# A change to a kernel

A Trainium2 kernel in raw Bass for eight cores. Each change is traced through the code before it is run; then its result is given, and at the end why.

## The inputs

From the reference program:

~~~python
D_MODEL = 1024
BATCH = 4
SEQ = 4096
DEPTH = 1
HEAD_DIM = 64
HEADS_PER_GROUP = 8
DILATION_GROUPS = ((128, 1), (512, 4), (2048, 16))
N_GROUPS = len(DILATION_GROUPS)
ATTN_QKV_WIDTH = N_GROUPS * HEADS_PER_GROUP * HEAD_DIM
ATTN_OUT_WIDTH = HEADS_PER_GROUP * HEAD_DIM
BAND_BLOCK = 128
ROPE_THETA = 10000.0
LRU_WIDTH = 1024
LRU_BLOCKS = 16
LRU_BLOCK_WIDTH = LRU_WIDTH // LRU_BLOCKS
CONV_WIDTH = 4
LRU_C = 8.0
N_BRANCHES = 2
SPLIT_SIZES = (ATTN_QKV_WIDTH, ATTN_QKV_WIDTH, ATTN_QKV_WIDTH, ATTN_OUT_WIDTH,
               LRU_WIDTH, LRU_WIDTH, N_BRANCHES * D_MODEL)
IN_WIDTH = sum(SPLIT_SIZES)
SPLIT_POINTS = [int(v) for v in np.cumsum(SPLIT_SIZES)[:-1]]
DEEPNORM_ALPHA = (2.0 * DEPTH) ** 0.25
DEEPNORM_BETA = (8.0 * DEPTH) ** -0.25
LN_EPS = 1e-5
NEG_INF = -1e30
def setup_inputs(seed: int = 0) -> dict:
    key = jax.random.key(seed)
    ks = jax.random.split(key, 16)
    L, D = DEPTH, D_MODEL
    x = jax.random.normal(ks[0], (BATCH, SEQ, D), jnp.float32)
    w_in = jax.random.normal(ks[1], (L, D, IN_WIDTH), jnp.float32) * D ** -0.5
    v_lo, v_hi = 2 * ATTN_QKV_WIDTH, 3 * ATTN_QKV_WIDTH
    col_scale = jnp.ones((IN_WIDTH,), jnp.float32).at[v_lo:v_hi].set(DEEPNORM_BETA)
    w_in = w_in * col_scale
    b_in = 0.02 * jax.random.normal(ks[2], (L, IN_WIDTH), jnp.float32)
    conv_w = jax.random.normal(ks[3], (L, CONV_WIDTH, LRU_WIDTH), jnp.float32) * CONV_WIDTH ** -0.5
    conv_b = 0.02 * jax.random.normal(ks[4], (L, LRU_WIDTH), jnp.float32)
    lru_wr = jax.random.normal(ks[5], (L, LRU_BLOCKS, LRU_BLOCK_WIDTH, LRU_BLOCK_WIDTH), jnp.float32) * LRU_BLOCK_WIDTH ** -0.5
    lru_br = 0.02 * jax.random.normal(ks[6], (L, LRU_WIDTH), jnp.float32)
    lru_wi = jax.random.normal(ks[7], (L, LRU_BLOCKS, LRU_BLOCK_WIDTH, LRU_BLOCK_WIDTH), jnp.float32) * LRU_BLOCK_WIDTH ** -0.5
    lru_bi = 0.02 * jax.random.normal(ks[8], (L, LRU_WIDTH), jnp.float32)
    a_c = jax.random.uniform(ks[9], (L, LRU_WIDTH), jnp.float32, 0.9, 0.999)
    a0 = a_c ** (1.0 / LRU_C)
    lru_lambda = jnp.log(a0) - jnp.log1p(-a0)
    w_attn_proj = jax.random.normal(ks[10], (L, ATTN_OUT_WIDTH, D), jnp.float32) * ATTN_OUT_WIDTH ** -0.5 * DEEPNORM_BETA
    w_lru_proj = jax.random.normal(ks[11], (L, LRU_WIDTH, D), jnp.float32) * LRU_WIDTH ** -0.5 * DEEPNORM_BETA
    w_out = jax.random.normal(ks[12], (L, D, D), jnp.float32) * D ** -0.5 * DEEPNORM_BETA
    b_out = 0.02 * jax.random.normal(ks[13], (L, D), jnp.float32)
    ln_gain = 1.0 + 0.02 * jax.random.normal(ks[14], (L, D), jnp.float32)
    ln_bias = 0.02 * jax.random.normal(ks[15], (L, D), jnp.float32)
    return {"x": x, "w_in": w_in, "b_in": b_in, "conv_w": conv_w, "conv_b": conv_b,
            "lru_wr": lru_wr, "lru_br": lru_br, "lru_wi": lru_wi, "lru_bi": lru_bi,
            "lru_lambda": lru_lambda, "w_attn_proj": w_attn_proj, "w_lru_proj": w_lru_proj,
            "w_out": w_out, "b_out": b_out, "ln_gain": ln_gain, "ln_bias": ln_bias}
~~~

## The kernel

This version passes the check below. Parts that the changes do not touch are left out, as marked.

~~~python
import contextlib
import numpy as np
import concourse.bass as bass
import concourse.mybir as mybir
from concourse.bass_utils import run_bass_kernel_spmd
F32 = mybir.dt.float32
BF16 = mybir.dt.bfloat16
AF = mybir.ActivationFunctionType
ALU = mybir.AluOpType
NT = 2048
ALPHA = 2.0 ** 0.25
LN_EPS = 1e-5
DILS = (1, 4, 16)
C_BIN, C_CW, C_CB, C_BR, C_BI, C_LAM, C_FLAG, C_ONE, C_MHALF, NCST = 0, 72, 104, 112, 120, 128, 136, 137, 138, 140
D_HBIN, D_HBR, D_HBI, D_HSC, D_SC1, D_FBU, D_TMP, NCST2 = 0, 72, 80, 88, 96, 104, 112, 128
B_ID, B_PM, B_ONES, B_M, B_MH = 0, 128, 256, 320, 576
def gview(ap, d, j):
    if d == 1:
        return ap[:, 512 * j:512 * j + 512]
    if d == 4:
        return ap.rearrange("p (m r) -> p r m", r=4)[:, j, :]
    return ap.rearrange("p (m r) -> p r m", r=16)[:, 4 * j:4 * j + 4, :]
def dstview(buf, d, j):
    if d == 1:
        return buf[:, 512 * j:512 * j + 512]
    if d == 4:
        return buf.rearrange("p (r m) -> p r m", r=4)[:, :, 128 * j:128 * j + 128]
    return buf.rearrange("p (r m) -> p r m", r=16)[:, :, 32 * j:32 * j + 32]
def srcview(flat, d):
    if d == 1:
        return flat
    return flat.rearrange("p (m r) -> p r m", r=d)
def like(flat, ref):
    sh = ref.shape
    if len(sh) == 2:
        return flat
    return flat.rearrange("p (a b) -> p a b", a=sh[1])
GROUP_HALO = {1: 128, 4: 512, 16: 2048}
def kind_tiles(kind, d):
    out = [("m", 512 * j, 512) for j in range(4)]
    if kind in ("k", "v"):
        if d == 16:
            out += [("h", 512 * j, 512) for j in range(4)]
        else:
            out.append(("h", 2048 - GROUP_HALO[d], GROUP_HALO[d]))
    return out
def key_tiles(d):
    return [(s, kt) for s in range(d) for kt in range(-1, 16 // d)]
WORDER = []
# ... lines 50 to 59 left out
def build():
    nc = bass.Bass("TRN2", target_bir_lowering=False)
    dt = lambda name, shape, kind="ExternalInput": nc.dram_tensor(name, shape, F32, kind=kind).ap()
    xT_d = dt("xT", [8, 128, 4096])
    xres_d = dt("xres", [16, 128, 1024])
    win_d = dt("win", [72, 128, 1024])
    cst_d = dt("cst", [128, NCST])
    cb_d = dt("cb", [128, 1024])
    tab_d = dt("tab", [4, 128, 2048])
    bd_d = dt("bd", [2, 128, 1024])
# ... lines 70 to 74 left out
    with contextlib.ExitStack() as st:
        sem = lambda name: st.enter_context(nc.semaphore(name))
        sb = lambda name, shape, dtp: st.enter_context(nc.sbuf_tensor("s_" + name, shape, dtp))
        ps = lambda name, shape, dtp: st.enter_context(nc.psum_tensor(name, shape, dtp))
        XT = sb("XT", [128, 8 * 4096], BF16)
        XTv = XT[:].rearrange("p (k t) -> p k t", k=8)
        AG = sb("AG", [128, 4 * NT], BF16)
        AGv = AG[:].rearrange("p (k t) -> p k t", k=4)
        cst = sb("cst", [128, NCST], F32)
        cst2 = sb("cst2", [128, NCST2], F32)
        CB = sb("CB", [128, 704], BF16)
        wst = [sb("wst%d" % i, [128, 1024], F32) for i in range(2)]
        ARENA_F = 29952
        arena = sb("arena", [128, ARENA_F], F32)
        wbf = [arena[:, ARENA_F - 1536 + 512 * i:ARENA_F - 1024 + 512 * i].bitcast(BF16) for i in range(3)]
        pA = [ps("pA%d" % i, [128, 512], F32) for i in range(2)]
        pB = ps("pB", [128, 512], F32)
        pS = [ps("pS%d" % i, [128, 512], F32) for i in range(2)]
# ... lines 93 to 96 left out
        SBANK = [pS[0], pS[1], pA[0], pA[1]]
        XYSET = [(pX, pY), (pB, pT32)]
        P4 = [pA[0], pA[1], pX, pY]
        class Carver:
            def __init__(self, off=0):
                self.off = off
            def f32(self, n):
                a = arena[:, self.off:self.off + n]
                self.off += n
                assert self.off <= ARENA_F, self.off
                return a
            def bf16(self, n):
                return self.f32(n // 2).bitcast(BF16)
        col = lambda c: cst[:, c:c + 1]
        col2 = lambda c: cst2[:, c:c + 1]
        ident = CB[:, B_ID:B_ID + 128]
        permm = CB[:, B_PM:B_PM + 128]
        ones64 = CB[:, B_ONES:B_ONES + 64]
        maskM = CB[:, B_M:B_M + 256]
        maskH = CB[:, B_MH:B_MH + 128]
        xmain = lambda kc: XTv[:, kc, 2048:4096]
        xhalo = lambda kc: XTv[:, kc, 0:2048]
        cv = Carver()
        tabs = [cv.f32(2048) for _ in range(4)]
        accX = cv.f32(2048)
        accY = cv.f32(2048)
        QTP = [cv.bf16(2048) for _ in range(2)]
        KT = cv.bf16(4096)
        KTm = KT[:, 2048:4096]
        VK = cv.bf16(4096)
# ... lines 127 to 129 left out
        NPS = 6
        PT = [[cv.bf16(256) for _ in range(NPS)] for _ in range(2)]
        sgz = cv.f32(512)
        sgt = cv.f32(512)
        SG = cv.bf16(2048)
        fin = KT.bitcast(F32)
        VTN = cv.bf16(4096)
        cv = Carver()
        HG = cv.bf16(8 * NT)
        HGv = HG.rearrange("p (k t) -> p k t", k=8)
        UO = 8
# ... lines 141 to 152 left out
        BDR = cv.bf16(1024)
        BDI = cv.bf16(1024)
        DG = cv.bf16(4 * 128)
        hinit = cv.f32(2)
        WG = lambda i: XTv[:, i // 2, 1024 * (i % 2):1024 * (i % 2) + 1024]
        WAP = As[0].bitcast(BF16)
        WLP = [Ms[0].bitcast(BF16), ICs[0].bitcast(BF16)]
        WO = [As[1].bitcast(BF16), Ms[1].bitcast(BF16)]
        cv.off = us_mark
        MG1 = cv.bf16(8 * 512)
        MGv = [ICs[1].bitcast(BF16).rearrange("p (k t) -> p k t", k=8), MG1.rearrange("p (k t) -> p k t", k=8)]
        cv.off = ct_mark
        row = [cv.f32(1024) for _ in range(4)]
        bcb = [cv.f32(1024) for _ in range(3)]
        th = [[wst[i][:, 0:512], wst[i][:, 512:1024]] for i in range(2)]
        lnb = sb("lnb", [128, 2 * 24], F32)
        stats = [lnb[:, 24 * i:24 * i + 12] for i in range(2)]
        mv = [lnb[:, 24 * i + 12:24 * i + 24] for i in range(2)]
        YA, YB, OUT = [pX, pS[0]], [pY, pS[1]], [(pB[:, 0:512], pT32)]
        TAIL = [(pB[:, 0:512], pT32), (pA[0][:, 0:512], pA[1][:, 0:512]), (pX[:, 0:512], pY[:, 0:512]), (pS[0][:, 0:512], pS[1][:, 0:512])]
        d_wg = [sem("d_wg%d" % i) for i in range(8)]
        d_wap = sem("d_wap")
        d_wlp = sem("d_wlp")
        d_wo = sem("d_wo")
        AGf = AG[:].bitcast(F32)
        STAGE = [AGf[:, 1024 * i:1024 * i + 1024] for i in range(4)] + [wst[0][:], wst[1][:]]
        d_stage = [sem("d_stage%d" % i) for i in range(len(STAGE))]
        s_cast = {e: sem("s_cast_" + e) for e in ("act", "dve", "pool")}
        LOADS, of_slot, of_cast = [], [[] for _ in STAGE], {"act": 0, "dve": 0, "pool": 0}
        def plan_load(name, dram, dst, slot, eng):
            of_cast[eng] += 1
            LOADS.append((name, dram, dst, slot, eng, of_cast[eng], of_slot[slot][-1] if of_slot[slot] else None,
                          16 * (len(of_slot[slot]) + 1)))
            of_slot[slot].append(len(LOADS) - 1)
        plan_load("cb", cb_d[:, 0:704], CB[:], 4, "act")
        wc = xn = 0
        for j in (2, 3, 0, 1):
            if j == 0:
                for k in range(3):
                    plan_load(("w", k), win_d[WORDER[k]], wbf[k % 3], 4 + wc % 2, "act")
                    wc += 1
            for kc in range(8):
                plan_load(("x", j, kc), xT_d[kc, :, 1024 * j:1024 * j + 1024], XTv[:, kc, 1024 * j:1024 * j + 1024],
                          wc % 6, ("act", "dve", "pool")[xn % 3])
                wc += 1
                xn += 1
        for k in range(3, 56):
            if k == 42:
                plan_load(("bd", 0), bd_d[0], BDR, 4 + wc % 2, "act")
                plan_load(("bd", 1), bd_d[1], BDI, 4 + (wc + 1) % 2, "act")
                wc += 2
            plan_load(("w", k), win_d[WORDER[k]], wbf[k % 3], 4 + wc % 2, "act")
            wc += 1
        AT = {L[0]: i for i, L in enumerate(LOADS)}
        d_cst = sem("d_cst")
        d_tab = sem("d_tab")
        s_const = sem("s_const")
        s_lam = sem("s_lam")
        s_pj = sem("s_pj")
        s_ev = sem("s_ev")
# ... lines 213 to 226 left out
        s_lp = sem("s_lp")
# ... lines 228 to 242 left out
        s_zp = sem("s_zp")
# ... lines 244 to 247 left out
        s_gA = sem("s_gA")
        s_gB = sem("s_gB")
# ... lines 250 to 268 left out
        NCONST = 5
        N_PJ, N_ROPE = 208, 168
        UNITS = [(ch, hf) for ch in range(8) for hf in range(2)]
        NU = len(UNITS)
        NSTEP = 4 * NU + 12
        WDONE = []
# ... lines 275 to 281 left out
        ATT_END = [(s_pj, N_PJ), (s_ev, N_PJ), (s_rope, N_ROPE), (s_S, 552), (s_ex, 552), (s_pv, 192), (s_acc, 96), (s_fin, 12),
                   (s_sg, 16), (s_t1, 120), (s_pm, 120), (s_tr, 72), (s_vk, 72)]
        LRU_END = [(s_lp, 64), (s_u, 64), (s_cv, 64), (s_c, 64), (s_gt, 128), (s_M, 64), (s_sq, 16), (s_ic, 64), (s_h, 64),
                   (s_zp, 32), (s_zt, 32), (s_hg, 32)]
        MRG_END = [(s_thA, 32), (s_thB, 32), (s_m1, 32), (s_m2, 32)]
        USE4, AT4 = [], {}
        seen = {"z": 0, "c": 0, "u": 0}
        for step in range(NSTEP):
# ... lines 290 to 301 left out
        FREE4 = {"z": s_zt, "c": s_c, "u": s_u}
        def sp_program(sp):
            sp.dma_start(out=cst[:], in_=cst_d[:, :]).then_inc(d_cst, 16)
            for name, dram, _, slot, _, _, prev, _ in LOADS:
                if name == ("w", 3):
                    for i in range(4):
                        sp.dma_start(out=tabs[i], in_=tab_d[i]).then_inc(d_tab, 16)
                if name == ("bd", 0):
                    for s_, v_ in ATT_END:
                        sp.wait_ge(s_, v_)
                if prev is not None:
                    sp.wait_ge(s_cast[LOADS[prev][4]], LOADS[prev][5])
                dst = STAGE[slot][:, 0:704] if name == "cb" else STAGE[slot]
                sp.dma_start(out=dst, in_=dram).then_inc(d_stage[slot], 16)
            for s_, v_ in LRU_END:
                sp.wait_ge(s_, v_)
            for tt in range(4):
                sp.dma_start(out=row[tt], in_=xres_d[tt]).then_inc(d_row[tt], 16)
            for i in range(3):
                sp.dma_start(out=bcb[i], in_=bc_d[i]).then_inc(d_bc[i], 16)
            for tt in range(16):
                sp.wait_ge(s_yo, tt + 1)
                sp.dma_start(out=y_d[tt], in_=row[tt % 4]).then_inc(d_y[tt % 4], 16)
                if tt + 4 < 16:
                    sp.wait_ge(d_y[tt % 4], 16 * (tt // 4 + 1))
                    sp.dma_start(out=row[tt % 4], in_=xres_d[tt + 4]).then_inc(d_row[tt % 4], 16)
            for i in range(4):
                sp.wait_ge(d_y[i], 16 * 4)
        def pe_program(pe):
            xt_ready = set()
            def wait_x(lo, hi):
                for j in range(lo // 1024, (hi - 1) // 1024 + 1):
                    if j in xt_ready:
                        continue
                    xt_ready.add(j)
                    top = {}
                    for kc in range(8):
                        L = LOADS[AT[("x", j, kc)]]
                        top[L[4]] = L[5]
                    for e, v in top.items():
                        pe.wait_ge(s_cast[e], v)
            def wait_w(k):
                pe.wait_ge(s_cast["act"], LOADS[AT[("w", k)]][5])
            def mm8(dst, w, mov):
                for kc in range(8):
                    ins = pe.matmul(dst, lhsT=w[:, 128 * kc:128 * kc + 128], rhs=mov(kc), start=(kc == 0), stop=(kc == 7))
                return ins
            n = k = rope = unit = quarter = tr = e0 = pv0 = vk = 0
            pend = None
            def permute(i, cols, at):
                pe.wait_ge(s_ev, at + 1)
                if i:
                    pe.wait_ge(s_t2, i)
                if quarter:
                    pe.wait_ge(s_acc, 2 * quarter)
                pe.matmul(pB[:, 0:cols], lhsT=permm, rhs=kn[i % 2][:, 0:cols], start=True, stop=True).then_inc(s_pm, 1)
            for pair in range(4):
                for kind, g in [("s", 0)] + [(q, g) for g in range(3) for q in "kqv"]:
                    d = DILS[g]
                    nb = 16 // d
                    wait_w(k)
                    for half, c0, cols in kind_tiles(kind, d):
                        mov = xmain if half == "m" else xhalo
                        off = 2048 if half == "m" else 0
                        wait_x(off + c0, off + c0 + cols)
                        if n >= 2:
                            pe.wait_ge(s_ev, n - 1)
                        mm8(pA[n % 2][:, 0:cols], wbf[k % 3], lambda kc: mov(kc)[:, c0:c0 + cols]).then_inc(s_pj, 1)
                        if pend is not None:
                            permute(*pend)
                            pend = None
# ... lines 373 to 379 left out
                    VM, VH = VTN[:, 2048:4096], VTN[:, 0:2048]
# ... lines 381 to 451 left out
            def bank4(use):
                q = AT4[use]
                if q >= 4:
                    kind, i = USE4[q - 4]
                    pe.wait_ge(FREE4[kind], i + 1)
                return P4[q % 4]
            for step in range(NSTEP):
                for _ in range(2):
                    pe.matmul(pS[1][:, 0:512], lhsT=ident, rhs=XTv[:, 0, 2048:2560], start=True, stop=True)
                t = step - 3
                if 0 <= t < 4 * NU:
                    ch = UNITS[t // 4][0]
                    if t == 0:
                        pe.wait_ge(s_cast["act"], LOADS[AT[("bd", 1)]][5])
                    pe.wait_ge(s_c, t + 1)
                    if t:
                        pe.wait_ge(s_th, t)
                    pe.matmul(pB[:, 0:512], lhsT=BDR[:, 128 * ch:128 * ch + 128], rhs=Ct[t % 3][:], start=True, stop=True).then_inc(s_gt, 1)
                    if t:
                        pe.wait_ge(s_ti, t)
                    pe.matmul(pS[0][:, 0:512], lhsT=BDI[:, 128 * ch:128 * ch + 128], rhs=Ct[t % 3][:], start=True, stop=True).then_inc(s_gt, 1)
                for v in range(NU):
                    j = step - (4 * v + 7)
                    if 0 <= j < 4 and UNITS[v][1] == 1:
                        ch = UNITS[v][0]
                        kz = 55 if ch == 7 else 42 + 2 * ch
                        if j == 0:
                            wait_w(kz)
                        bank = bank4(("z", zi))
                        mm8(bank[:, 0:512], wbf[kz % 3], lambda kc: xmain(kc)[:, 512 * j:512 * j + 512]).then_inc(s_zp, 1)
                        zi += 1
                t = step - 1
                if 0 <= t < 4 * NU:
# ... lines 485 to 495 left out
                if t < 4 * NU:
# ... lines 497 to 499 left out
                    if j == 0 and hf == 0:
                        wait_w(ku)
                    bank = bank4(("u", t))
                    lo = 2048 * hf + 512 * j
                    mm8(bank[:, 0:512], wbf[ku % 3], lambda kc: XTv[:, kc, lo:lo + 512]).then_inc(s_lp, 1)
            def output(tt, banks, freed):
                for hf in range(2):
                    pe.wait_ge(s_mg, 8 * (tt // 4) + 8)
                    if tt == 0:
                        pe.wait_ge(d_wo, 16 * 8)
                    if freed:
                        pe.wait_ge(s_ysum, freed)
                    for kc in range(8):
                        ins = pe.matmul(banks[hf], lhsT=MGv[(tt // 4) % 2][:, kc, 128 * (tt % 4):128 * (tt % 4) + 128],
                                        rhs=WO[kc // 4][:, 1024 * (kc % 4) + 512 * hf:1024 * (kc % 4) + 512 * hf + 512],
                                        start=(kc == 0), stop=(kc == 7))
                    ins.then_inc(s_o, 1)
# ... lines 517 to 522 left out
            for j in range(4):
                sl = slice(512 * j, 512 * j + 512)
                for dc in range(8):
                    if j == 0:
                        pe.wait_ge(d_wg[dc], 32)
                    if t:
                        pe.wait_ge(s_thA, t)
                    mm8(pA[0][:, 0:512], WG(2 * dc), lambda kc: xmain(kc)[:, sl]).then_inc(s_gA, 1)
                    if t:
                        pe.wait_ge(s_thB, t)
                    mm8(pA[1][:, 0:512], WG(2 * dc + 1), lambda kc: xmain(kc)[:, sl]).then_inc(s_gB, 1)
                    if t >= 2:
                        pe.wait_ge(s_m1, t - 1)
                    if t == 0:
# ... lines 537 to 555 left out
            for s_, v_ in MRG_END:
                pe.wait_ge(s_, v_)
            for i in range(4):
                output(12 + i, TAIL[i], 24 if i == 0 else 0)
        def act_program(act):
            def cast(name):
                _, _, dst, slot, _, _, _, landed = LOADS[AT[name]]
                act.wait_ge(d_stage[slot], landed)
                src = STAGE[slot][:, 0:704] if name == "cb" else STAGE[slot]
                act.activation(out=dst, in_=src, func=AF.Identity).then_inc(s_cast["act"], 1)
            def cast_w(k):
                s_, v_ = WDONE[k - 3]
                act.wait_ge(s_, v_)
                cast(("w", k))
            for L in LOADS[:AT[("w", 3)]]:
                if L[4] == "act":
                    cast(L[0])
            act.wait_ge(d_cst, 16)
            act.activation(out=cst2[:, D_TMP:D_TMP + 8], in_=cst[:, C_LAM:C_LAM + 8], func=AF.Exp, scale=-1.0).then_inc(s_lam, 1)
            act.wait_ge(s_lam, 1)
            act.activation(out=cst2[:, D_TMP + 8:D_TMP + 16], in_=cst2[:, D_TMP:D_TMP + 8], func=AF.Ln, bias=col(C_ONE),
# ... lines 577 to 579 left out
            for pair in range(4):
                for kind, g in [("s", 0)] + [(q, g) for g in range(3) for q in "kqv"]:
                    d = DILS[g]
                    nb = 16 // d
                    c = WORDER[k]
                    if k >= 1:
                        cast_w(k + 2)
                    for half, c0, cols in kind_tiles(kind, d):
                        act.wait_ge(s_pj, n + 1)
                        src = pA[n % 2][:, 0:cols]
                        if kind == "s":
                            if sg:
                                act.wait_ge(s_sg, sg)
                            act.activation(out=sgz[:], in_=src, func=AF.Identity, bias=col(C_BIN + c), scale=1.0).then_inc(s_sgz, 1)
                            act.activation(out=sgt[:], in_=src, func=AF.Tanh, bias=col2(D_HBIN + c), scale=0.5).then_inc(s_ev, 1)
                            sg += 1
                        elif kind == "v":
# ... lines 597 to 626 left out
                    unit += 1
            for s_, v_ in ATT_END:
                act.wait_ge(s_, v_)
            cast(("bd", 0))
            cast(("bd", 1))
            zi = 0
            for step in range(NSTEP):
                t = step - 3
                if 0 <= t < 4 * NU:
# ... lines 636 to 646 left out
                    if t >= 8:
                        act.wait_ge(s_h, t - 7)
                    act.activation(out=As[hf][:, sl], in_=thr[:], func=AF.Exp, bias=col2(D_HSC + ch), scale=col2(D_HSC + ch)).then_inc(s_A, 1)
                    act.activation(out=Ms[hf][:, sl], in_=thr[:], func=AF.Exp, bias=col2(D_SC1 + ch), scale=col2(D_SC1 + ch)).then_inc(s_M, 1)
                for v in range(NU):
                    ch, hf = UNITS[v]
                    if step == 4 * v + 6:
                        act.wait_ge(s_M, 4 * v + 4)
                        act.activation(out=Ms[hf][:], in_=Ms[hf][:], func=AF.Sqrt, bias=col(C_ONE), scale=-1.0).then_inc(s_sq, 1)
                        if hf == 1 and ch < 7:
                            cast_w(42 + 2 * ch + 1)
                    j = step - (4 * v + 7)
                    if 0 <= j < 4 and hf == 1:
                        c2, zk = 48 + ch, j % 2
                        act.wait_ge(s_zp, zi + 1)
                        bank = P4[AT4[("z", zi)] % 4]
                        if zi >= 2:
                            act.wait_ge(s_hg, zi - 1)
                        act.activation(out=zb[zk][:], in_=bank[:, 0:512], func=AF.Identity, bias=col(C_BIN + c2), scale=1.0).then_inc(s_z, 1)
                        act.activation(out=thb[zk][:], in_=bank[:, 0:512], func=AF.Tanh, bias=col2(D_HBIN + c2), scale=0.5).then_inc(s_zt, 1)
                        zi += 1
                t = step
                if t < 4 * NU and t % 8 == 0 and t:
                    cast_w(39 + 2 * UNITS[t // 4][0] + 1)
            for t in range(32):
                dc = t % 8
                act.wait_ge(s_gA, t + 1)
                if t >= 2:
                    act.wait_ge(s_mg, t - 1)
                act.activation(out=th[0][t % 2], in_=pA[0][:, 0:512], func=AF.Tanh, bias=col2(D_HBIN + 56 + dc), scale=0.5).then_inc(s_thA, 1)
                act.wait_ge(s_gB, t + 1)
                act.activation(out=th[1][t % 2], in_=pA[1][:, 0:512], func=AF.Tanh, bias=col2(D_HBIN + 64 + dc), scale=0.5).then_inc(s_thB, 1)
        def dve_program(dve):
            def cast(name):
                _, _, dst, slot, _, _, _, landed = LOADS[AT[name]]
                dve.wait_ge(d_stage[slot], landed)
                dve.tensor_copy(out=dst, in_=STAGE[slot]).then_inc(s_cast["dve"], 1)
            for L in LOADS[:AT[("w", 3)]]:
                if L[4] == "dve":
                    cast(L[0])
            dve.wait_ge(d_cst, 16)
            ts = lambda lo, hi, src, f: dve.tensor_scalar(out=cst2[:, lo:hi], in0=src, scalar1=f, scalar2=None, op0=ALU.mult)
            ts(D_HBIN, D_HBIN + 72, cst[:, C_BIN:C_BIN + 72], 0.5).then_inc(s_const, 1)
# ... lines 690 to 694 left out
            dve.memset(QTP[0][64:128, :], 0.0).then_inc(s_qz, 1)
            dve.memset(QTP[1][0:64, :], 0.0).then_inc(s_qz, 1)
            dve.wait_ge(s_const, NCONST)
            dve.wait_ge(d_tab, 64)
            rope = unit = adds = sg = tr = pv0 = S0 = acc = fins = 0
            for pair in range(4):
                for kind, g in [("s", 0)] + [(q, g) for g in range(3) for q in "kqv"]:
                    d = DILS[g]
                    nb = 16 // d
                    if kind == "s":
                        for j in range(4):
                            dve.wait_ge(s_ev, 52 * pair + j + 1)
                            dve.wait_ge(s_sgz, sg + 1)
                            if fins:
# ... lines 709 to 712 left out
                    elif kind in ("k", "q"):
                        for half, c0, cols in kind_tiles(kind, d):
# ... lines 715 to 723 left out
                                dsts = [(KT[:, 0:512].rearrange("p (r m) -> p r m", r=4), 0, 128)]
                            else:
                                dsts = [(KT[:, 0:128], 0, 128)]
                            dve.wait_ge(s_pm, rope + 1)
                            if adds:
                                dve.wait_ge(s_rope, adds)
                            dve.tensor_tensor(out=t2[:, 0:cols], in0=pB[:, 0:cols], in1=stab, op=ALU.mult).then_inc(s_t2, 1)
                            dve.wait_ge(s_t1, rope + 1)
                            dve.wait_ge(s_t2, rope + 1)
                            if S0:
                                dve.wait_ge(s_S, S0)
# ... lines 735 to 772 left out
                dve.tensor_tensor(out=fin, in0=fin, in1=accX, op=ALU.mult).then_inc(s_fin, 1)
                dve.wait_ge(s_fin, fins + 2)
                dve.wait_ge(s_sg, sg)
                if pair == 0:
                    for e in ("act", "dve", "pool"):
                        dve.wait_ge(s_cast[e], max(L[5] for L in LOADS[:AT[("w", 3)]] if L[4] == e))
                dve.scalar_tensor_tensor(out=AGv[:, pair, :], in0=fin, scalar=0.5, in1=SG, op0=ALU.mult, op1=ALU.mult).then_inc(s_fin, 1)
                fins += 3
            for s_, v_ in ATT_END:
                dve.wait_ge(s_, v_)
            mains = hinits = tails = 0
            for step in range(NSTEP):
                for v in range(NU):
                    ch, hf = UNITS[v]
# ... lines 787 to 870 left out
            def residual(tt):
                x = row[tt % 4]
                dve.wait_ge(d_row[tt % 4], 16 * (tt // 4 + 1))
                dve.wait_ge(d_bc[0], 16)
                dve.scalar_tensor_tensor(out=x, in0=x, scalar=ALPHA, in1=bcb[0], op0=ALU.mult, op1=ALU.add).then_inc(s_xb, 1)
# ... lines 876 to 891 left out
            def normalise(tt):
                x, m = row[tt % 4], mv[tt % 2]
                dve.wait_ge(s_ysum, 2 * tt + 2)
                dve.wait_ge(s_ag, tt + 1)
                dve.wait_ge(d_bc[1], 16)
                dve.scalar_tensor_tensor(out=x, in0=x, scalar=m[:, 0:1], in1=bcb[1], op0=ALU.subtract, op1=ALU.mult).then_inc(s_yg, 1)
                dve.wait_ge(s_rs, tt + 1)
                dve.wait_ge(s_yg, tt + 1)
                dve.wait_ge(d_bc[2], 16)
                dve.scalar_tensor_tensor(out=x, in0=x, scalar=m[:, 3:4], in1=bcb[2], op0=ALU.mult, op1=ALU.add).then_inc(s_yo, 1)
# ... lines 902 to 928 left out
                if tt < 15:
                    residual(tt + 1)
        def pool_program(pool):
            def cast(name):
                _, _, dst, slot, _, _, _, landed = LOADS[AT[name]]
                pool.wait_ge(d_stage[slot], landed)
                pool.tensor_copy(out=dst, in_=STAGE[slot]).then_inc(s_cast["pool"], 1)
            for L in LOADS[:AT[("w", 3)]]:
                if L[4] == "pool":
                    cast(L[0])
            pool.wait_ge(d_tab, 64)
            rope = n = 0
            for pair in range(4):
                for kind, g in [("s", 0)] + [(q, g) for g in range(3) for q in "kqv"]:
                    d = DILS[g]
                    for half, c0, cols in kind_tiles(kind, d):
                        if kind in ("k", "q"):
                            ctab = tabs[0 if half == "m" else 2][:, c0:c0 + cols]
                            pool.wait_ge(s_ev, n + 1)
                            if rope >= 2:
                                r2 = rope - 1
                                adds = 0
                                for i, q in enumerate(ROPE_ADDS[:r2]):
                                    adds += q
                                pool.wait_ge(s_rope, adds)
                            pool.tensor_tensor(out=t1[rope % 2][:, 0:cols], in0=kn[rope % 2][:, 0:cols], in1=ctab, op=ALU.mult).then_inc(s_t1, 1)
                            rope += 1
                        n += 1
            pool.wait_ge(s_lp, 60)
            for dc in range(8):
                pool.dma_start(out=WG(2 * dc), in_=win_d[56 + dc]).then_inc(d_wg[dc], 16)
                pool.dma_start(out=WG(2 * dc + 1), in_=win_d[64 + dc]).then_inc(d_wg[dc], 16)
            pool.wait_ge(s_h, 60)
            for kc in range(4):
                pool.dma_start(out=WAP[:, 1024 * kc:1024 * kc + 1024], in_=wap_d[kc]).then_inc(d_wap, 16)
            for kc in range(8):
                pool.dma_start(out=WLP[kc // 4][:, 1024 * (kc % 4):1024 * (kc % 4) + 1024], in_=wlp_d[kc]).then_inc(d_wlp, 16)
            pool.wait_ge(s_h, 64)
            for kc in range(8):
                pool.dma_start(out=WO[kc // 4][:, 1024 * (kc % 4):1024 * (kc % 4) + 1024], in_=wo_d[kc]).then_inc(d_wo, 16)
            for tt in range(16):
                m = mv[tt % 2]
                pool.wait_ge(s_ve, tt + 1)
                if tt >= 2:
                    pool.wait_ge(s_yo, tt - 1)
                pool.tensor_tensor(out=m[:, 3:4], in0=m[:, 2:3], in1=col(C_MHALF), op=ALU.pow).then_inc(s_rs, 1)
        ROPE_ADDS = []
# ... lines 976 to 980 left out
            def _(e):
                sp_program(e)
            @block.tensor
            def _(e):
                pe_program(e)
            @block.scalar
            def _(e):
                act_program(e)
            @block.vector
            def _(e):
                dve_program(e)
            @block.gpsimd
            def _(e):
                pool_program(e)
    return nc
def _rope_tables(pos0):
    half = 32
    inv_freq = (10000.0 ** (-np.arange(half, dtype=np.float32) / half)).astype(np.float32)
    pos = np.arange(pos0, pos0 + 2048, dtype=np.float32)
    ang = pos[None, :] * inv_freq[:, None]
    cos = np.cos(ang).astype(np.float32)
    sin = np.sin(ang).astype(np.float32)
    p = np.arange(128)
    i = p % 32
    sign = np.where((p % 64) < 32, -1.0, 1.0).astype(np.float32)
    return cos[i], sin[i] * sign[:, None]
def _consts_bf(flag):
    cb = np.zeros((128, 1024), np.float32)
# ... lines 1009 to 1017 left out
    NEG = -1000.0
    cur = np.where(k <= q, 0.0, NEG).astype(np.float32)
    prev = np.where(k >= q, 0.0, NEG).astype(np.float32)
# ... lines 1021 to 1024 left out
_NC_CACHE = {}
def kernel(x, w_in, b_in, conv_w, conv_b, lru_wr, lru_br, lru_wi, lru_bi, lru_lambda,
# ... lines 1027 to 1029 left out
    W = f(w_in)[0]
    win_l = f(W.reshape(8, 128, 72, 128).transpose(2, 1, 0, 3).reshape(72, 128, 1024))
    colmaj = lambda v, n: f(np.asarray(v, np.float32).reshape(n, 128).T)
    bd = np.zeros((2, 8, 128, 128), np.float32)
    for t, wsrc in enumerate((f(lru_wr)[0], f(lru_wi)[0])):
        for ch in range(8):
# ... lines 1036 to 1045 left out
    for c in range(8):
        b, half = c // 2, c % 2
# ... lines 1048 to 1050 left out
        xT = np.concatenate([xh.T, xm.T], axis=1)
        cst = np.zeros((128, NCST), np.float32)
        cst[:, C_BIN:C_BIN + 72] = colmaj(f(b_in)[0], 72)
        for ch in range(8):
# ... lines 1055 to 1063 left out
        cm, sm = _rope_tables(half * 2048)
        chh, shh = _rope_tables(0)
        in_maps.append({
            "xT": f(xT.reshape(8, 128, 4096)),
            "xres": f(xm.reshape(16, 128, 1024)),
            "win": win_l,
            "cst": cst,
# ... lines 1071 to 1083 left out
        b, half = c // 2, c % 2
# ... lines 1085 to 1087 left out
~~~

## The check

Each version is built for the chip and then run in the instruction-level simulator with its race detector on. The run must end, and the outputs must be finite and agree with the reference within bounds. A version can fail by a data race, a semaphore race, a deadlock, NaN or inf, wrong values, a read of memory that it has not written, or a refusal by the build. The simulator fills memory that was never written with NaN and refuses most reads of bytes that still belong to an earlier tile. The race detector takes semaphore waits and drains, with what follows from them, as order. Queue order serves between TensorE's matmuls and transposes, except in the row-tile case below; on another engine it does not order a compute instruction's write after an earlier compute instruction's read, whatever the distance. It also counts as data races, when nothing orders them, two engines on one PSUM bank and 32-partition quadrant, reads included; two matmuls from different row tiles of one tiling mode into one bank and quadrant; and two Pool instructions in which different Q7 cores both read or both write the same 16 partitions, the cores being counted from each operand's start partition. A wait on an engine's compute instruction covers its earlier compute instructions. Most reads of SBUF or PSUM bytes last written under another tensor's name are refused, padding included.

## Change 1, to the kernel above

~~~diff
--- before.py
+++ after.py
@@ -77,16 +77,17 @@
         sb = lambda name, shape, dtp: st.enter_context(nc.sbuf_tensor("s_" + name, shape, dtp))
         ps = lambda name, shape, dtp: st.enter_context(nc.psum_tensor(name, shape, dtp))
         XT = sb("XT", [128, 8 * 4096], BF16)
-        XTv = XT[:].rearrange("p (k t) -> p k t", k=8)
+        XTv = XT[:].rearrange("p (t k c) -> p t k c", t=8, k=8)
         AG = sb("AG", [128, 4 * NT], BF16)
         AGv = AG[:].rearrange("p (k t) -> p k t", k=4)
         cst = sb("cst", [128, NCST], F32)
         cst2 = sb("cst2", [128, NCST2], F32)
         CB = sb("CB", [128, 704], BF16)
-        wst = [sb("wst%d" % i, [128, 1024], F32) for i in range(2)]
-        ARENA_F = 29952
+        NW = 6
+        wbfs = sb("wbf", [128, NW * 1024], BF16)
+        wbf = [wbfs[:, 1024 * i:1024 * i + 1024] for i in range(NW)]
+        ARENA_F = 28688
         arena = sb("arena", [128, ARENA_F], F32)
-        wbf = [arena[:, ARENA_F - 1536 + 512 * i:ARENA_F - 1024 + 512 * i].bitcast(BF16) for i in range(3)]
         pA = [ps("pA%d" % i, [128, 512], F32) for i in range(2)]
         pB = ps("pB", [128, 512], F32)
         pS = [ps("pS%d" % i, [128, 512], F32) for i in range(2)]
@@ -114,8 +115,7 @@
         ones64 = CB[:, B_ONES:B_ONES + 64]
         maskM = CB[:, B_M:B_M + 256]
         maskH = CB[:, B_MH:B_MH + 128]
-        xmain = lambda kc: XTv[:, kc, 2048:4096]
-        xhalo = lambda kc: XTv[:, kc, 0:2048]
+        xcols = lambda kc, lo, cols: XTv[:, lo // 512, kc, lo % 512:lo % 512 + cols]
         cv = Carver()
         tabs = [cv.f32(2048) for _ in range(4)]
         accX = cv.f32(2048)
@@ -154,7 +154,7 @@
         BDI = cv.bf16(1024)
         DG = cv.bf16(4 * 128)
         hinit = cv.f32(2)
-        WG = lambda i: XTv[:, i // 2, 1024 * (i % 2):1024 * (i % 2) + 1024]
+        WG = lambda i: XT[:, 1024 * i:1024 * i + 1024]
         WAP = As[0].bitcast(BF16)
         WLP = [Ms[0].bitcast(BF16), ICs[0].bitcast(BF16)]
         WO = [As[1].bitcast(BF16), Ms[1].bitcast(BF16)]
@@ -163,8 +163,8 @@
         MGv = [ICs[1].bitcast(BF16).rearrange("p (k t) -> p k t", k=8), MG1.rearrange("p (k t) -> p k t", k=8)]
         cv.off = ct_mark
         row = [cv.f32(1024) for _ in range(4)]
-        bcb = [cv.f32(1024) for _ in range(3)]
-        th = [[wst[i][:, 0:512], wst[i][:, 512:1024]] for i in range(2)]
+        bcb = [cv.f32(1024), cv.f32(1024), wbfs[:, 4096:6144].bitcast(F32)]
+        th = [[wbf[2 * h + i].bitcast(F32) for i in range(2)] for h in range(2)]
         lnb = sb("lnb", [128, 2 * 24], F32)
         stats = [lnb[:, 24 * i:24 * i + 12] for i in range(2)]
         mv = [lnb[:, 24 * i + 12:24 * i + 24] for i in range(2)]
@@ -174,38 +174,14 @@
         d_wap = sem("d_wap")
         d_wlp = sem("d_wlp")
         d_wo = sem("d_wo")
-        AGf = AG[:].bitcast(F32)
-        STAGE = [AGf[:, 1024 * i:1024 * i + 1024] for i in range(4)] + [wst[0][:], wst[1][:]]
-        d_stage = [sem("d_stage%d" % i) for i in range(len(STAGE))]
-        s_cast = {e: sem("s_cast_" + e) for e in ("act", "dve", "pool")}
-        LOADS, of_slot, of_cast = [], [[] for _ in STAGE], {"act": 0, "dve": 0, "pool": 0}
-        def plan_load(name, dram, dst, slot, eng):
-            of_cast[eng] += 1
-            LOADS.append((name, dram, dst, slot, eng, of_cast[eng], of_slot[slot][-1] if of_slot[slot] else None,
-                          16 * (len(of_slot[slot]) + 1)))
-            of_slot[slot].append(len(LOADS) - 1)
-        plan_load("cb", cb_d[:, 0:704], CB[:], 4, "act")
-        wc = xn = 0
-        for j in (2, 3, 0, 1):
-            if j == 0:
-                for k in range(3):
-                    plan_load(("w", k), win_d[WORDER[k]], wbf[k % 3], 4 + wc % 2, "act")
-                    wc += 1
-            for kc in range(8):
-                plan_load(("x", j, kc), xT_d[kc, :, 1024 * j:1024 * j + 1024], XTv[:, kc, 1024 * j:1024 * j + 1024],
-                          wc % 6, ("act", "dve", "pool")[xn % 3])
-                wc += 1
-                xn += 1
-        for k in range(3, 56):
-            if k == 42:
-                plan_load(("bd", 0), bd_d[0], BDR, 4 + wc % 2, "act")
-                plan_load(("bd", 1), bd_d[1], BDI, 4 + (wc + 1) % 2, "act")
-                wc += 2
-            plan_load(("w", k), win_d[WORDER[k]], wbf[k % 3], 4 + wc % 2, "act")
-            wc += 1
-        AT = {L[0]: i for i, L in enumerate(LOADS)}
+        d_cb = sem("d_cb")
+        d_x = [sem("d_x%d" % i) for i in range(8)]
+        d_w = [sem("d_w%d" % i) for i in range(NW)]
+        d_bd = sem("d_bd")
+        XORDER = (4, 5, 6, 7, 3, 2, 1, 0)
         d_cst = sem("d_cst")
         d_tab = sem("d_tab")
+        d_tabh = sem("d_tabh")
         s_const = sem("s_const")
         s_lam = sem("s_lam")
         s_pj = sem("s_pj")
@@ -302,17 +278,11 @@
         FREE4 = {"z": s_zt, "c": s_c, "u": s_u}
         def sp_program(sp):
             sp.dma_start(out=cst[:], in_=cst_d[:, :]).then_inc(d_cst, 16)
-            for name, dram, _, slot, _, _, prev, _ in LOADS:
-                if name == ("w", 3):
-                    for i in range(4):
-                        sp.dma_start(out=tabs[i], in_=tab_d[i]).then_inc(d_tab, 16)
-                if name == ("bd", 0):
-                    for s_, v_ in ATT_END:
-                        sp.wait_ge(s_, v_)
-                if prev is not None:
-                    sp.wait_ge(s_cast[LOADS[prev][4]], LOADS[prev][5])
-                dst = STAGE[slot][:, 0:704] if name == "cb" else STAGE[slot]
-                sp.dma_start(out=dst, in_=dram).then_inc(d_stage[slot], 16)
+            for i in range(2):
+                sp.dma_start(out=tabs[i], in_=tab_d[i]).then_inc(d_tab, 16)
+            sp.wait_ge(d_x[XORDER[3]], 16)
+            for i in range(2, 4):
+                sp.dma_start(out=tabs[i], in_=tab_d[i]).then_inc(d_tabh, 16)
             for s_, v_ in LRU_END:
                 sp.wait_ge(s_, v_)
             for tt in range(4):
@@ -330,18 +300,12 @@
         def pe_program(pe):
             xt_ready = set()
             def wait_x(lo, hi):
-                for j in range(lo // 1024, (hi - 1) // 1024 + 1):
-                    if j in xt_ready:
-                        continue
-                    xt_ready.add(j)
-                    top = {}
-                    for kc in range(8):
-                        L = LOADS[AT[("x", j, kc)]]
-                        top[L[4]] = L[5]
-                    for e, v in top.items():
-                        pe.wait_ge(s_cast[e], v)
+                for j in range(lo // 512, (hi - 1) // 512 + 1):
+                    if j not in xt_ready:
+                        xt_ready.add(j)
+                        pe.wait_ge(d_x[j], 16)
             def wait_w(k):
-                pe.wait_ge(s_cast["act"], LOADS[AT[("w", k)]][5])
+                pe.wait_ge(d_w[k % NW], 16 * (k // NW + 1))
             def mm8(dst, w, mov):
                 for kc in range(8):
                     ins = pe.matmul(dst, lhsT=w[:, 128 * kc:128 * kc + 128], rhs=mov(kc), start=(kc == 0), stop=(kc == 7))
@@ -350,6 +314,8 @@
             pend = None
             def permute(i, cols, at):
                 pe.wait_ge(s_ev, at + 1)
+                if i == 0:
+                    pe.wait_ge(d_cb, 16)
                 if i:
                     pe.wait_ge(s_t2, i)
                 if quarter:
@@ -361,12 +327,11 @@
                     nb = 16 // d
                     wait_w(k)
                     for half, c0, cols in kind_tiles(kind, d):
-                        mov = xmain if half == "m" else xhalo
                         off = 2048 if half == "m" else 0
                         wait_x(off + c0, off + c0 + cols)
                         if n >= 2:
                             pe.wait_ge(s_ev, n - 1)
-                        mm8(pA[n % 2][:, 0:cols], wbf[k % 3], lambda kc: mov(kc)[:, c0:c0 + cols]).then_inc(s_pj, 1)
+                        mm8(pA[n % 2][:, 0:cols], wbf[k % NW], lambda kc: xcols(kc, off + c0, cols)).then_inc(s_pj, 1)
                         if pend is not None:
                             permute(*pend)
                             pend = None
@@ -457,12 +422,12 @@
                 return P4[q % 4]
             for step in range(NSTEP):
                 for _ in range(2):
-                    pe.matmul(pS[1][:, 0:512], lhsT=ident, rhs=XTv[:, 0, 2048:2560], start=True, stop=True)
+                    pe.matmul(pS[1][:, 0:512], lhsT=ident, rhs=XT[:, 16384:16896], start=True, stop=True)
                 t = step - 3
                 if 0 <= t < 4 * NU:
                     ch = UNITS[t // 4][0]
                     if t == 0:
-                        pe.wait_ge(s_cast["act"], LOADS[AT[("bd", 1)]][5])
+                        pe.wait_ge(d_bd, 32)
                     pe.wait_ge(s_c, t + 1)
                     if t:
                         pe.wait_ge(s_th, t)
@@ -478,7 +443,7 @@
                         if j == 0:
                             wait_w(kz)
                         bank = bank4(("z", zi))
-                        mm8(bank[:, 0:512], wbf[kz % 3], lambda kc: xmain(kc)[:, 512 * j:512 * j + 512]).then_inc(s_zp, 1)
+                        mm8(bank[:, 0:512], wbf[kz % NW], lambda kc: xcols(kc, 2048 + 512 * j, 512)).then_inc(s_zp, 1)
                         zi += 1
                 t = step - 1
                 if 0 <= t < 4 * NU:
@@ -501,7 +466,7 @@
                         wait_w(ku)
                     bank = bank4(("u", t))
                     lo = 2048 * hf + 512 * j
-                    mm8(bank[:, 0:512], wbf[ku % 3], lambda kc: XTv[:, kc, lo:lo + 512]).then_inc(s_lp, 1)
+                    mm8(bank[:, 0:512], wbf[ku % NW], lambda kc: xcols(kc, lo, 512)).then_inc(s_lp, 1)
             def output(tt, banks, freed):
                 for hf in range(2):
                     pe.wait_ge(s_mg, 8 * (tt // 4) + 8)
@@ -527,10 +492,10 @@
                         pe.wait_ge(d_wg[dc], 32)
                     if t:
                         pe.wait_ge(s_thA, t)
-                    mm8(pA[0][:, 0:512], WG(2 * dc), lambda kc: xmain(kc)[:, sl]).then_inc(s_gA, 1)
+                    mm8(pA[0][:, 0:512], WG(2 * dc), lambda kc: xcols(kc, 2048 + 512 * j, 512)).then_inc(s_gA, 1)
                     if t:
                         pe.wait_ge(s_thB, t)
-                    mm8(pA[1][:, 0:512], WG(2 * dc + 1), lambda kc: xmain(kc)[:, sl]).then_inc(s_gB, 1)
+                    mm8(pA[1][:, 0:512], WG(2 * dc + 1), lambda kc: xcols(kc, 2048 + 512 * j, 512)).then_inc(s_gB, 1)
                     if t >= 2:
                         pe.wait_ge(s_m1, t - 1)
                     if t == 0:
@@ -558,18 +523,6 @@
             for i in range(4):
                 output(12 + i, TAIL[i], 24 if i == 0 else 0)
         def act_program(act):
-            def cast(name):
-                _, _, dst, slot, _, _, _, landed = LOADS[AT[name]]
-                act.wait_ge(d_stage[slot], landed)
-                src = STAGE[slot][:, 0:704] if name == "cb" else STAGE[slot]
-                act.activation(out=dst, in_=src, func=AF.Identity).then_inc(s_cast["act"], 1)
-            def cast_w(k):
-                s_, v_ = WDONE[k - 3]
-                act.wait_ge(s_, v_)
-                cast(("w", k))
-            for L in LOADS[:AT[("w", 3)]]:
-                if L[4] == "act":
-                    cast(L[0])
             act.wait_ge(d_cst, 16)
             act.activation(out=cst2[:, D_TMP:D_TMP + 8], in_=cst[:, C_LAM:C_LAM + 8], func=AF.Exp, scale=-1.0).then_inc(s_lam, 1)
             act.wait_ge(s_lam, 1)
@@ -582,8 +535,6 @@
                     d = DILS[g]
                     nb = 16 // d
                     c = WORDER[k]
-                    if k >= 1:
-                        cast_w(k + 2)
                     for half, c0, cols in kind_tiles(kind, d):
                         act.wait_ge(s_pj, n + 1)
                         src = pA[n % 2][:, 0:cols]
@@ -627,8 +578,6 @@
                     unit += 1
             for s_, v_ in ATT_END:
                 act.wait_ge(s_, v_)
-            cast(("bd", 0))
-            cast(("bd", 1))
             zi = 0
             for step in range(NSTEP):
                 t = step - 3
@@ -653,8 +602,6 @@
                     if step == 4 * v + 6:
                         act.wait_ge(s_M, 4 * v + 4)
                         act.activation(out=Ms[hf][:], in_=Ms[hf][:], func=AF.Sqrt, bias=col(C_ONE), scale=-1.0).then_inc(s_sq, 1)
-                        if hf == 1 and ch < 7:
-                            cast_w(42 + 2 * ch + 1)
                     j = step - (4 * v + 7)
                     if 0 <= j < 4 and hf == 1:
                         c2, zk = 48 + ch, j % 2
@@ -665,9 +612,6 @@
                         act.activation(out=zb[zk][:], in_=bank[:, 0:512], func=AF.Identity, bias=col(C_BIN + c2), scale=1.0).then_inc(s_z, 1)
                         act.activation(out=thb[zk][:], in_=bank[:, 0:512], func=AF.Tanh, bias=col2(D_HBIN + c2), scale=0.5).then_inc(s_zt, 1)
                         zi += 1
-                t = step
-                if t < 4 * NU and t % 8 == 0 and t:
-                    cast_w(39 + 2 * UNITS[t // 4][0] + 1)
             for t in range(32):
                 dc = t % 8
                 act.wait_ge(s_gA, t + 1)
@@ -677,13 +621,6 @@
                 act.wait_ge(s_gB, t + 1)
                 act.activation(out=th[1][t % 2], in_=pA[1][:, 0:512], func=AF.Tanh, bias=col2(D_HBIN + 64 + dc), scale=0.5).then_inc(s_thB, 1)
         def dve_program(dve):
-            def cast(name):
-                _, _, dst, slot, _, _, _, landed = LOADS[AT[name]]
-                dve.wait_ge(d_stage[slot], landed)
-                dve.tensor_copy(out=dst, in_=STAGE[slot]).then_inc(s_cast["dve"], 1)
-            for L in LOADS[:AT[("w", 3)]]:
-                if L[4] == "dve":
-                    cast(L[0])
             dve.wait_ge(d_cst, 16)
             ts = lambda lo, hi, src, f: dve.tensor_scalar(out=cst2[:, lo:hi], in0=src, scalar1=f, scalar2=None, op0=ALU.mult)
             ts(D_HBIN, D_HBIN + 72, cst[:, C_BIN:C_BIN + 72], 0.5).then_inc(s_const, 1)
@@ -695,7 +632,6 @@
             dve.memset(QTP[0][64:128, :], 0.0).then_inc(s_qz, 1)
             dve.memset(QTP[1][0:64, :], 0.0).then_inc(s_qz, 1)
             dve.wait_ge(s_const, NCONST)
-            dve.wait_ge(d_tab, 64)
             rope = unit = adds = sg = tr = pv0 = S0 = acc = fins = 0
             for pair in range(4):
                 for kind, g in [("s", 0)] + [(q, g) for g in range(3) for q in "kqv"]:
@@ -724,6 +660,7 @@
                                 dsts = [(KT[:, 0:512].rearrange("p (r m) -> p r m", r=4), 0, 128)]
                             else:
                                 dsts = [(KT[:, 0:128], 0, 128)]
+                            dve.wait_ge(*((d_tab, 32) if half == "m" else (d_tabh, 32)))
                             dve.wait_ge(s_pm, rope + 1)
                             if adds:
                                 dve.wait_ge(s_rope, adds)
@@ -773,13 +710,11 @@
                 dve.tensor_tensor(out=fin, in0=fin, in1=accX, op=ALU.mult).then_inc(s_fin, 1)
                 dve.wait_ge(s_fin, fins + 2)
                 dve.wait_ge(s_sg, sg)
-                if pair == 0:
-                    for e in ("act", "dve", "pool"):
-                        dve.wait_ge(s_cast[e], max(L[5] for L in LOADS[:AT[("w", 3)]] if L[4] == e))
                 dve.scalar_tensor_tensor(out=AGv[:, pair, :], in0=fin, scalar=0.5, in1=SG, op0=ALU.mult, op1=ALU.mult).then_inc(s_fin, 1)
                 fins += 3
             for s_, v_ in ATT_END:
                 dve.wait_ge(s_, v_)
+            dve.wait_ge(d_cb, 16)
             mains = hinits = tails = 0
             for step in range(NSTEP):
                 for v in range(NU):
@@ -929,21 +864,28 @@
                 if tt < 15:
                     residual(tt + 1)
         def pool_program(pool):
-            def cast(name):
-                _, _, dst, slot, _, _, _, landed = LOADS[AT[name]]
-                pool.wait_ge(d_stage[slot], landed)
-                pool.tensor_copy(out=dst, in_=STAGE[slot]).then_inc(s_cast["pool"], 1)
-            for L in LOADS[:AT[("w", 3)]]:
-                if L[4] == "pool":
-                    cast(L[0])
-            pool.wait_ge(d_tab, 64)
-            rope = n = 0
+            def load_w(k):
+                if k >= NW:
+                    s_, v_ = WDONE[k - NW]
+                    pool.wait_ge(s_, v_)
+                pool.dma_start(out=wbf[k % NW], in_=win_d[WORDER[k]]).then_inc(d_w[k % NW], 16)
+            for i, t in enumerate(XORDER):
+                if i < NW:
+                    load_w(i)
+                pool.dma_start(out=XT[:, 4096 * t:4096 * t + 4096], in_=xT_d[t]).then_inc(d_x[t], 16)
+                if i == 0:
+                    pool.dma_start(out=CB[:], in_=cb_d[:, 0:704]).then_inc(d_cb, 16)
+            rope = n = k = 0
             for pair in range(4):
                 for kind, g in [("s", 0)] + [(q, g) for g in range(3) for q in "kqv"]:
                     d = DILS[g]
+                    if k >= 3:
+                        load_w(k + 4)
+                    k += 1
                     for half, c0, cols in kind_tiles(kind, d):
                         if kind in ("k", "q"):
                             ctab = tabs[0 if half == "m" else 2][:, c0:c0 + cols]
+                            pool.wait_ge(*((d_tab, 32) if half == "m" else (d_tabh, 32)))
                             pool.wait_ge(s_ev, n + 1)
                             if rope >= 2:
                                 r2 = rope - 1
@@ -954,6 +896,12 @@
                             pool.tensor_tensor(out=t1[rope % 2][:, 0:cols], in0=kn[rope % 2][:, 0:cols], in1=ctab, op=ALU.mult).then_inc(s_t1, 1)
                             rope += 1
                         n += 1
+            for s_, v_ in ATT_END:
+                pool.wait_ge(s_, v_)
+            pool.dma_start(out=BDR, in_=bd_d[0]).then_inc(d_bd, 16)
+            pool.dma_start(out=BDI, in_=bd_d[1]).then_inc(d_bd, 16)
+            for k in range(44, 56):
+                load_w(k)
             pool.wait_ge(s_lp, 60)
             for dc in range(8):
                 pool.dma_start(out=WG(2 * dc), in_=win_d[56 + dc]).then_inc(d_wg[dc], 16)
@@ -1064,7 +1012,7 @@
         cm, sm = _rope_tables(half * 2048)
         chh, shh = _rope_tables(0)
         in_maps.append({
-            "xT": f(xT.reshape(8, 128, 4096)),
+            "xT": f(xT.reshape(8, 128, 8, 512).transpose(2, 1, 0, 3).reshape(8, 128, 4096)),
             "xres": f(xm.reshape(16, 128, 1024)),
             "win": win_l,
             "cst": cst,
~~~

### Trace

1. The diff, hunk by hunk.
- XT becomes tile-major: `XTv` is `p t k c`, 8 tiles of 512 tokens. `wst` goes, a tensor `wbf` of `NW = 6` slots comes, `ARENA_F` falls to 28688.
- `xmain`/`xhalo` become `xcols`.
- `WG(i)` becomes `XT[:, 1024*i:...]`.
- `bcb[2]` and `th` move into `wbfs`.
- The staging plan and `s_cast` go; `d_cb`, `d_x[8]`, `d_w[6]`, `d_bd`, `d_tabh` come.
- SP loads only cst, tabs (split in two) and the tail.
- PE waits and operands use the new names; `permute` gains a `d_cb` wait.
- ACT and DVE lose casts; DVE gains `d_tab`/`d_tabh` and `d_cb` waits.
- Pool issues casting DMAs for weights (through `load_w`), x, CB, BDR and BDI.
- The host permutes `xT`.

2. Space. Printed SBUF bytes per partition are XT 65536, AG 16384, cst 560, cst2 512, CB 1408, wbf 12288, arena 114752, lnb 192: 211632. Usable is about 208 KiB. The old sum was 65536+16384+560+512+1408+8192+119808+192 = 212592, so the new one is 960 smaller. For the arena, the old carved regions had to stay below 29952-1536 = 28416 to avoid the weight slots; 28688 lies above that, and the third carve loses one 1024-float row. Space closes.

3. Layout. `xcols(kc, lo, cols)` takes tile lo//512 at offset lo%512. The narrow halo tile for d=1 has lo=1920: tile 3, offset 384, 128 columns, ending at 512. For d=4 lo=1536 gives tile 3 whole. No slice crosses a tile. The host makes `(kc,p,t,c)` into `(t,p,kc,c)`, then `[8,128,4096]`, matching `XT[:, 4096*t:...]`. The warm-up operand `XT[:, 16384:16896]` is tile 4, kc 0, the old columns 2048:2560. The values agree.

4. Casting DMAs. All fp32-to-bf16 loads leave from Pool. The Trainium skill's DMA page says casting during a DMA belongs to the GpSimd path, so the engine is legal.

5. x and table waits. `wait_x` waits `d_x[j] >= 16` for each touched tile, one DMA per semaphore. Main tables: two DMAs on `d_tab`, awaited at the full 32; halo tables likewise on `d_tabh`. Both readers, DVE and Pool, choose by `half`. CB is first read by PE at `permute` with i = 0, which waits `d_cb`; later PE work follows it. These close on the printed lines.

6. Reuse of XT for `WG`: does a DMA overwrite a tile still being read? `WG` spans 0..16383, tiles 0 to 3, the halo. Pool waits `s_lp >= 60`; u projections 60..63 are hf=1 with lo from 2048, tiles 4 to 7. The halo reads are finished by that wait.

7. Reuse of `wbfs` at the tail. `th` takes slots 0..3, `bcb[2]` slots 4 and 5. The `bcb` DMA follows LRU_END (s_lp 64, s_zp 32), after the last weight reads. `th` is written after `s_gA`, a PE increment later than the LRU matmuls. Same tensor name throughout. Nothing found.

8. Weight loads, counted one by one. The first loop is:
`for i, t in enumerate(XORDER): if i < NW: load_w(i)`
XORDER has 8 entries, so i = 0..5 loads w0..w5 into slots 0..5, each `d_w` reaching 16. The second loop has
`if k >= 3: load_w(k + 4)` then `k += 1`,
with k starting at 0. Trips k = 0, 1, 2 load nothing. Trip k = 3 loads w7, k = 4 loads w8, and the last, k = 39 (4 pairs of 10 kinds), loads w43. The final loop loads 44..55. Is w6 loaded anywhere? The ranges are 0..5, 7..43 and 44..55; the printed program has no other `load_w`, and no other engine increments `d_w`. So w6 is never loaded.

9. Who needs w6? Trip 6 of the PE's attention loop is kind "v", g=1 (order: s, k0, q0, v0, k1, q1, v1). It runs `wait_w(6)`: `pe.wait_ge(d_w[0], 16 * (6 // 6 + 1))`, that is `d_w[0] >= 32`. At that point w0 has brought it to 16. The next load in slot 0 is w12.

10. Can w12 supply the 16 and turn this into wrong values? `load_w(12)` is issued at Pool trip k = 8 and first waits `WDONE[6]`. The lines that fill WDONE are left out, but Pool does not even get that far. At trip 7 (kind "k", g=2) it waits `s_ev >= n+1` for that projection's evacuation. ACT evacuates only after `s_pj` from PE trip 7, and PE sits at trip 6. Trip 6 itself gives Pool no compute work.

Counts: w0 gives 4 tiles; k0 5, q0 4, v0 5; k1 5, q1 4, before v1. So at trip 6 n = 27, and `s_pj` stops at 27. At trip 7 Pool has passed v1's 5 tiles and has n = 32, so it asks `s_ev >= 33`, which needs 33 projections. That cannot occur.

11. Does an earlier load stop first? Trips 3..6 load w7..w10, reusing slots 1..4 after WDONE[1..4], all weights PE finishes before trip 6. w11 at trip 7 awaits WDONE[5], also before it. Those loads can proceed, and the PE waits for w7 onward are never reached. The cycle is therefore PE on `d_w[0]`, Pool on `s_ev`, ACT on `s_pj`; DVE and SP starve behind them.

12. Remaining places. BDR/BDI wait for ATT_END and PE awaits both on `d_bd >= 32`; w44..w55 wait on their own slots. All lie past the stall.

13. Weighing. The missing w6 stops the run on every schedule, because no increment can bring `d_w[0]` to 32 while PE waits. The buffer moves, table waits and reuse of XT showed no earlier fault on printed lines, and the build sums fit. The forecast is a hang in the first pair, at the group-1 v projection.

Verdict before the run: it deadlocks (chance of passing: 2 in 100).

### Result

The version deadlocked.

~~~text
DeadlockException: Deadlock detected!
simulate(): machine quiescent with 5 timeline(s) still parked — deadlock:
  Core 0: PE waits for PL, PL waits for ACT, ACT waits for PE.
  Core 0: PE is stuck at I-714 (EventSemaphore, just before kernel.py:311): d_w0 (Sem120) is 16 and must be >= 32. PL I-16782 (DMACopy, kernel.py:871) would add 16, but comes 32 instructions after I-16750, where PL is stuck; 7 more instructions would add to it.
  Core 0: PL is stuck at I-16750 (EventSemaphore, just before kernel.py:896): s_ev (Sem133) is 27 and must be >= 33. ACT I-9797 (Activation, kernel.py:551) would add 1, but comes 2 instructions after I-9795, where ACT is stuck; 180 more instructions would add to it.
  Core 0: ACT is stuck at I-9795 (EventSemaphore, just before kernel.py:551): s_pj (Sem132) is 27 and must be >= 28. PE I-723 (Matmult, kernel.py:311) would add 1, but comes 9 instructions after I-714, where PE is stuck; 180 more instructions would add to it.
  Core 0: DVE is stuck at I-13144 (EventSemaphore, just before kernel.py:667): s_pm (Sem137) is 17 and must be >= 18. PE I-727 (Matmult, kernel.py:323) would add 1, but comes 13 instructions after I-714, where PE is stuck; 102 more instructions would add to it.
  Core 0: SP is stuck at I-52 (EventSemaphore, just after kernel.py:285): s_lp (Sem148) is 0 and must be >= 64. PE I-6401 (Matmult, kernel.py:311) would add 1, but comes 5687 instructions after I-714, where PE is stuck; 63 more instructions would add to it.
~~~

## Trying a fix

Steps 8 to 11 found this: PE at `wait_w(6)` sees `d_w0` at 16, not 32; Pool wants `s_ev` 33 with 27; ACT wants `s_pj` 28. The repair must load w6 once, between w0 and w12: starting `load_w(k + 4)` at k = 2 does.

~~~diff
--- before.py
+++ after.py
@@ -880,5 +880,5 @@
                 for kind, g in [("s", 0)] + [(q, g) for g in range(3) for q in "kqv"]:
                     d = DILS[g]
-                    if k >= 3:
+                    if k >= 2:
                         load_w(k + 4)
                     k += 1
~~~

The loads become 0..5, 6..43 and 44..55, each once, in the slot order that `wait_w` counts. Trip 2 waits `WDONE[0]`, which likely marks the end of the s projection; nothing PE needs for that waits on Pool. No space changes. The remaining risk is order that the removed `s_cast` waits once supplied, or a fault in the LRU or tail code that the early stall hid. Chance of passing: 82 in 100.

The patched version passed the check.

The run confirms that the missing load was the whole fault: nothing hidden behind the stall fails the check, though the patched version was not run on a chip. It is a cure, giving up nothing of the change. "nothing PE needs for that waits on Pool" is inexact: the s projection needs w0 and the main x tiles, which Pool issues before trip 2. The reading of `WDONE[0]` was a guess at left-out lines.

## Why change 1 failed

The rule comes from the code and the message: a wait needs an increment that does not itself depend on that wait. Before the change, three chunks were planned ahead and `if k >= 1:` / `cast_w(k + 2)` began at chunk 3, so prologue and loop met without a gap. A chip would hang too; the Trainium skill's page on hangs lists an unsatisfiable set of semaphore waits as a usual cause.

The trace in hindsight. The forecast was right, and by the real cause. Step 8 decided it by listing the `load_w` ranges; steps 9 and 10 gave the values that the message prints. Recounted, the projections before group-1 "v" are 4+5+4+5+5+4 = 27, and its 5 tiles make 32. Step 2's bound of 28416 was not shown for `row` and `bcb`, which load only after `LRU_END`, when the weight slots have been read for the last time.

Step 11 on slots 1 to 5 rested on `WDONE`, whose lines are left out; the message bears out that Pool reached its `s_ev` wait. The pass of the patched version settles, for the simulator only, the doubts over layout, space and reuse in steps 2 to 7.

To carry over. When weight loads are split between a prologue and a loop that prefetches ahead, list the indices each part issues and check that they cover every chunk once; here the first chunk that the loop loads must be `NW`, the one after the prologue's last.
